# Decay weights, diagonal score sums and step order in the chunk output phase of the Fourier/SSD block

A Trainium2 kernel in Tile, reviewed for correctness before it was run.

## The reference

~~~python
import math
import jax, jax.numpy as jnp
from jax import lax
import numpy as np
D_MODEL = 1024
BATCH = 1
SEQ = 2048
DEPTH = 1
GRID_W = 64
CTX_LEN = 256
D_MIX = D_MODEL
F_WIDTH = D_MIX // 4
N_FGROUPS = 4
FGROUP_DIM = F_WIDTH // N_FGROUPS
SSD_WIDTH = D_MIX - F_WIDTH
SSD_HEAD_DIM = 64
SSD_HEADS = SSD_WIDTH // SSD_HEAD_DIM
SSD_GROUPS = 4
HEADS_PER_GROUP = SSD_HEADS // SSD_GROUPS
D_STATE = 128
BC_WIDTH = SSD_GROUPS * D_STATE
CONV_DIM = SSD_WIDTH + 2 * BC_WIDTH
D_CONV = 7
CHUNK = 128
XBC_OFF = F_WIDTH + SSD_WIDTH
IN_WIDTH = XBC_OFF + CONV_DIM + 2 * SSD_HEADS
D_FF = -(-8 * D_MODEL // (3 * 256)) * 256
N_MOD = 6
EPS = 1e-6
kernel_name = 'fourier_ssd_hybrid_prefix_block'
def rms_norm(x, g):
    xf = x.astype(jnp.float32)
    y = xf * lax.rsqrt(jnp.mean(xf * xf, axis=-1, keepdims=True) + EPS)
    return (y * g.astype(jnp.float32)).astype(x.dtype)
def modulate(h, shift, scale):
    return h * (1 + scale) + shift
def conv_rows(u, w, bias, rows, row_len):
    b, L, ch = u.shape
    half = D_CONV // 2
    up = jnp.pad(u.reshape(b, rows, row_len, ch), ((0, 0), (0, 0), (half, half), (0, 0)))
    out = bias
    for k in range(D_CONV):
        out = out + up[:, :, k:k + row_len, :] * w[:, k]
    return out.reshape(b, L, ch)
def fourier_mix(u):
    b, L, _ = u.shape
    ug = u.reshape(b, L, N_FGROUPS, FGROUP_DIM).astype(jnp.float32)
    yf = jnp.fft.fft2(ug, axes=(1, 3), norm='ortho').real
    return yf.reshape(b, L, F_WIDTH).astype(u.dtype)
def ssd_scan(xdt, dA, Bm, Cm, h0, with_output):
    b, L = xdt.shape[:2]
    nc = L // CHUNK
    xq = xdt.reshape(b, nc, CHUNK, SSD_GROUPS, HEADS_PER_GROUP, SSD_HEAD_DIM)
    aq = dA.reshape(b, nc, CHUNK, SSD_GROUPS, HEADS_PER_GROUP)
    Bq = Bm.reshape(b, nc, CHUNK, SSD_GROUPS, D_STATE)
    Cq = Cm.reshape(b, nc, CHUNK, SSD_GROUPS, D_STATE)
    a_cs = jnp.cumsum(aq, axis=2)
    a_end = a_cs[:, :, -1]
    st = jnp.einsum('bcsgn,bcsgr,bcsgrp->bcgrpn', Bq, jnp.exp(a_end[:, :, None] - a_cs), xq)
    def step(h, inp):
        s_c, a_c = inp
        return jnp.exp(a_c)[..., None, None] * h + s_c, h
    h_fin, h_in = lax.scan(step, h0, (jnp.moveaxis(st, 1, 0), jnp.moveaxis(a_end, 1, 0)))
    if not with_output:
        return None, h_fin
    h_in = jnp.moveaxis(h_in, 0, 1)
    seg = a_cs[:, :, :, None] - a_cs[:, :, None]
    lower = jnp.tril(jnp.ones((CHUNK, CHUNK), dtype=bool))[:, :, None, None]
    decay = jnp.exp(jnp.where(lower, seg, -jnp.inf))
    scores = jnp.einsum('bcqgn,bcsgn->bcqsg', Cq, Bq)
    y_diag = jnp.einsum('bcqsg,bcqsgr,bcsgrp->bcqgrp', scores, decay, xq)
    y_off = jnp.einsum('bcqgn,bcgrpn,bcqgr->bcqgrp', Cq, h_in, jnp.exp(a_cs))
    return (y_diag + y_off).reshape(b, L, SSD_HEADS, SSD_HEAD_DIM), h_fin
def ssd_direction(xs, Bm, Cm, dt_raw, dt_bias, a_log, h0, with_output):
    b, L, _ = xs.shape
    dt = jax.nn.softplus(dt_raw.astype(jnp.float32) + dt_bias.astype(jnp.float32))
    dA = dt * -jnp.exp(a_log.astype(jnp.float32))
    xdt = xs.reshape(b, L, SSD_HEADS, SSD_HEAD_DIM) * dt[..., None]
    return ssd_scan(xdt, dA, Bm.reshape(b, L, SSD_GROUPS, D_STATE),
                    Cm.reshape(b, L, SSD_GROUPS, D_STATE), h0, with_output)
def ssd_bidir(xs, Bm, Cm, dt_raw, dt_bias, a_log, h0_fwd, h0_bwd, with_output):
    flip = lambda t: jnp.flip(t, axis=1)
    y_f, h_f = ssd_direction(xs, Bm, Cm, dt_raw[..., :SSD_HEADS], dt_bias[0], a_log[0], h0_fwd, with_output)
    y_b, h_b = ssd_direction(flip(xs), flip(Bm), flip(Cm), flip(dt_raw[..., SSD_HEADS:]),
                             dt_bias[1], a_log[1], h0_bwd, with_output)
    y = y_f + flip(y_b) if with_output else None
    return y, h_f, h_b
def mixer_inputs(h, w_in, conv_w, conv_b, rows, row_len, full):
    p = h @ (w_in if full else w_in[:, XBC_OFF:])
    if full:
        u_f, z, rest = p[..., :F_WIDTH], p[..., F_WIDTH:XBC_OFF], p[..., XBC_OFF:]
    else:
        u_f, z, rest = None, None, p
    xbc = jax.nn.silu(conv_rows(rest[..., :CONV_DIM], conv_w, conv_b, rows, row_len))
    dt_raw = rest[..., CONV_DIM:]
    xs = xbc[..., :SSD_WIDTH]
    Bm = xbc[..., SSD_WIDTH:SSD_WIDTH + BC_WIDTH]
    Cm = xbc[..., SSD_WIDTH + BC_WIDTH:]
    return u_f, z, xs, Bm, Cm, dt_raw
def mixer_output(u_f, z, xs, y, d_skip, g_ssd, w_out):
    b, L, _ = xs.shape
    y = y + xs.reshape(b, L, SSD_HEADS, SSD_HEAD_DIM) * d_skip[:, None]
    y = y.reshape(b, L, SSD_WIDTH).astype(xs.dtype)
    y = rms_norm(y * jax.nn.silu(z), g_ssd)
    return jnp.concatenate([fourier_mix(u_f), y], axis=-1) @ w_out
def swiglu(h, w_gate, w_up, w_down):
    return (jax.nn.silu(h @ w_gate) * (h @ w_up)) @ w_down
def setup_inputs(seed: int = 0) -> dict:
    key = jax.random.key(seed)
    ks = jax.random.split(key, 24)
    nrm = lambda k, shape, fan_in: jax.random.normal(k, shape, jnp.float32) * fan_in ** -0.5
    gain = lambda k, n: 1.0 + 0.05 * jax.random.normal(k, (DEPTH, n), jnp.float32)
    dt0 = jnp.exp(jax.random.uniform(ks[10], (DEPTH, 2, SSD_HEADS), jnp.float32)
                  * (math.log(0.1) - math.log(0.001)) + math.log(0.001))
    return {
        'x': jax.random.normal(ks[0], (BATCH, SEQ, D_MODEL), jnp.float32),
        'c': jax.random.normal(ks[1], (BATCH, D_MODEL), jnp.float32),
        'ctx': jax.random.normal(ks[2], (BATCH, CTX_LEN, D_MODEL), jnp.float32),
        'c_ctx': jax.random.normal(ks[3], (D_MODEL,), jnp.float32),
        'w_ada': nrm(ks[4], (DEPTH, D_MODEL, N_MOD * D_MODEL), D_MODEL),
        'b_ada': 0.01 * jax.random.normal(ks[5], (DEPTH, N_MOD * D_MODEL), jnp.float32),
        'g_pre_mix': gain(ks[6], D_MODEL),
        'g_post_mix': gain(ks[7], D_MODEL),
        'g_pre_ffn': gain(ks[8], D_MODEL),
        'g_post_ffn': gain(ks[9], D_MODEL),
        'w_in': nrm(ks[11], (DEPTH, D_MODEL, IN_WIDTH), D_MODEL),
        'conv_w': nrm(ks[12], (DEPTH, CONV_DIM, D_CONV), D_CONV),
        'conv_b': 0.01 * jax.random.normal(ks[13], (DEPTH, CONV_DIM), jnp.float32),
        'dt_bias': dt0 + jnp.log(-jnp.expm1(-dt0)),
        'a_log': jnp.log(jax.random.uniform(ks[14], (DEPTH, 2, SSD_HEADS), jnp.float32, 1.0, 16.0)),
        'd_skip': 1.0 + 0.1 * jax.random.normal(ks[15], (DEPTH, SSD_HEADS), jnp.float32),
        'g_ssd': gain(ks[16], SSD_WIDTH),
        'w_out': nrm(ks[17], (DEPTH, D_MIX, D_MODEL), D_MIX),
        'w_gate': nrm(ks[18], (DEPTH, D_MODEL, D_FF), D_MODEL),
        'w_up': nrm(ks[19], (DEPTH, D_MODEL, D_FF), D_MODEL),
        'w_down': nrm(ks[20], (DEPTH, D_FF, D_MODEL), D_FF),
    }
def reference(x, c, ctx, c_ctx, w_ada, b_ada, g_pre_mix, g_post_mix, g_pre_ffn, g_post_ffn,
              w_in, conv_w, conv_b, dt_bias, a_log, d_skip, g_ssd, w_out, w_gate, w_up, w_down):
    b = x.shape[0]
    rows = x.shape[1] // GRID_W
    ctx_len = ctx.shape[1]
    h0 = jnp.zeros((b, SSD_GROUPS, HEADS_PER_GROUP, SSD_HEAD_DIM, D_STATE), jnp.float32)
    for l in range(DEPTH):
        keep_ctx = l + 1 < DEPTH
        mx = (jax.nn.silu(c) @ w_ada[l] + b_ada[l])[:, None, :]
        sm_x, cm_x, gm_x, sf_x, cf_x, gf_x = jnp.split(mx, N_MOD, axis=-1)
        mc = jax.nn.silu(c_ctx) @ w_ada[l] + b_ada[l]
        sm_c, cm_c, gm_c, sf_c, cf_c, gf_c = jnp.split(mc, N_MOD, axis=-1)
        hc = modulate(rms_norm(ctx, g_pre_mix[l]), sm_c, cm_c)
        uf_c, z_c, xs_c, B_c, C_c, dt_c = mixer_inputs(hc, w_in[l], conv_w[l], conv_b[l], 1, ctx_len, keep_ctx)
        y_c, hf_c, hb_c = ssd_bidir(xs_c, B_c, C_c, dt_c, dt_bias[l], a_log[l], h0, h0, keep_ctx)
        hx = modulate(rms_norm(x, g_pre_mix[l]), sm_x, cm_x)
        uf_x, z_x, xs_x, B_x, C_x, dt_x = mixer_inputs(hx, w_in[l], conv_w[l], conv_b[l], rows, GRID_W, True)
        y_x, _, _ = ssd_bidir(xs_x, B_x, C_x, dt_x, dt_bias[l], a_log[l], hf_c, hb_c, True)
        x = x + gm_x * rms_norm(mixer_output(uf_x, z_x, xs_x, y_x, d_skip[l], g_ssd[l], w_out[l]), g_post_mix[l])
        hx2 = modulate(rms_norm(x, g_pre_ffn[l]), sf_x, cf_x)
        x = x + gf_x * rms_norm(swiglu(hx2, w_gate[l], w_up[l], w_down[l]), g_post_ffn[l])
        if keep_ctx:
            out_c = mixer_output(uf_c, z_c, xs_c, y_c, d_skip[l], g_ssd[l], w_out[l])
            ctx = ctx + gm_c * rms_norm(out_c, g_post_mix[l])
            hc2 = modulate(rms_norm(ctx, g_pre_ffn[l]), sf_c, cf_c)
            ctx = ctx + gf_c * rms_norm(swiglu(hc2, w_gate[l], w_up[l], w_down[l]), g_post_ffn[l])
    return x
_drawn_inputs = setup_inputs
def setup_inputs(seed=0):
    import zlib
    import numpy as np
    out = dict(_drawn_inputs(seed))
    spreads = {}
    factors = {'ctx': 5.439, 'c_ctx': 3.494, 'b_ada': 3.351, 'conv_b': 8.0, 'd_skip': 27.769}
    for name, (base, spread) in spreads.items():
        noise = np.random.default_rng([zlib.crc32(name.encode()), seed]).standard_normal(out[name].shape)
        drawn = base * np.exp(spread * noise) if base else spread * noise
        out[name] = __import__('jax').numpy.asarray(drawn.astype(out[name].dtype))
    for name, factor in factors.items():
        out[name] = (out[name] * factor).astype(out[name].dtype)
    return out
~~~

## The kernel before

This version passed the check below.

Parts that the change does not touch are left out, as marked.

~~~python
import heapq
import math
from contextlib import ExitStack
from types import SimpleNamespace
import numpy as np
import concourse.bass as bass
import concourse.tile as tile
from concourse import mybir
from concourse._compat import with_exitstack
F32 = mybir.dt.float32
F32R = mybir.dt.float32r
BF16 = mybir.dt.bfloat16
I32 = mybir.dt.int32
AF = mybir.ActivationFunctionType
ALU = mybir.AluOpType
PSUM = bass.MemoryType.PSUM
DRAM = bass.MemoryType.DRAM
P = 128
D = 1024
KD = D // P
SEQ = 2048
CTX = 256
NCH = SEQ // P
HALF = 1024
ROW = 64
UF0, Z0, X0, B0, C0, DT0 = 0, 256, 1024, 1792, 2304, 2816
XB, BB, CB, ZB = 6, 4, 4, 6
NH = 12
HD = 64
NG = 4
HPG = 3
GW = HPG * HD
DFF = 2816
NF = DFF // P
EPS = 1e-6
# ... lines 36 to 131 left out
def fourier_ssd_block(ctx, tc, a):
    nc = tc.nc
    pace = Pace()
    V, S, G, T = (Paced(e, n, pace) for e, n in
# ... lines 136 to 147 left out
    cp = ctx.enter_context(tc.tile_pool(name="cp", bufs=1))
    sm = ctx.enter_context(tc.tile_pool(name="sm", bufs=1))
    dp = ctx.enter_context(tc.tile_pool(name="dp", bufs=1, space=DRAM))
    pms = ExitStack()
    pm = pms.enter_context(tc.tile_pool(name="pm", bufs=2, space=PSUM))
    ap = ctx.enter_context(tc.tile_pool(name="ap", bufs=2))
    wp = ctx.enter_context(tc.tile_pool(name="wp", bufs=2))
    gs = ExitStack()
    cq = gs.enter_context(tc.tile_pool(name="cq", bufs=1))
    g_ = gs.enter_context(tc.tile_pool(name="g", bufs=2))
    pxs = ExitStack()
    px = pxs.enter_context(tc.tile_pool(name="px", bufs=2, space=PSUM))
    def mm():
        return pm.tile([P, 2, 512], F32, tag="mm", name="mm")
    def pair():
        return px.tile([P, 2, 512], F32, tag="y", name="y", bufs=1)
    def bank():
        return px.tile([P, 512], F32, tag="a", name="a")
    def act(slot, dt=F32R, shape=(P, KD, 512)):
        return ap.tile(list(shape), dt, tag=slot, name="act" + slot)
    def scratch(name, shape):
        return dp.tile(shape, F32, tag=name, name=name)
    def wload(src, shape):
        raw = wp.tile(shape, F32, tag="raw", name="raw", bufs=4)
        dma(raw, src)
        return raw
    def wparts(raw, shape, engine=V, first=None, pool=wp, tags=("hi", "lo")):
        hi = pool.tile(shape, F32R, tag=tags[0], name="hi")
        (first.tensor_copy if first else S.copy)(hi, raw)
        lo = pool.tile(shape, F32R, tag=tags[1], name="lo")
# ... lines 178 to 181 left out
    def rsqrt_steps(ssq, n, scale, out):
        ms = sm.tile([P, n], F32, tag="rq_ms", name="rq_ms", bufs=4)
        V.tensor_scalar(ms, ssq, scale, EPS, ALU.mult, ALU.add)
        yield
        y = sm.tile([P, n], F32, tag="rq_y", name="rq_y", bufs=7)
# ... lines 187 to 199 left out
    ident = cp.tile([P, P], F32, name="ident")
    put(ident, a["k_c"][:, 0:P])
    kc = cq.tile([P, 2 * P + 24 + 256], F32, name="kc")
# ... lines 203 to 205 left out
    ones = cp.tile([P, P], F32, name="ones")
    V.memset(ones, 1.0)
    mhalf = cp.tile([P, 4], F32, name="mhalf")
    V.memset(mhalf, -0.5)
    def load_rows(pool, src, tags=("xt",) * 4):
        xt = []
        for t, rows in enumerate(src):
            xx = pool.tile([P, D], F32, tag=tags[t], name="xt", bufs=4 if tags[t] == "xt" else 2)
# ... lines 214 to 216 left out
    def norm_steps(pool, xt, junk="v"):
        n = len(xt)
        ssq = pool.tile([P, 4], F32, tag="ssq", name="ssq")
        for t in range(n):
            jk = pool.tile([P, D], BF16, tag=junk, name="junk")
# ... lines 222 to 229 left out
    def modulate_steps(pool, xt, hi, lo, scol, shcol, psum, tags=("v",), share=False, ks=range(KD)):
        n = len(xt)
        w = n * P
        for k in ks:
# ... lines 234 to 236 left out
            v = pool.tile([P, 512], F32, tag=tags[k % len(tags)], name="v")
# ... lines 238 to 247 left out
    crow = g_.tile([16, P], F32, tag="v", name="crow")
# ... lines 249 to 254 left out
    ccol = cp.tile([P, 16], F32, name="ccol")
    V.tensor_copy(ccol, pt[:, 0:16])
    ccol2 = ccol.rearrange("p (j k) -> p k j", j=2)
    vrow = g_.tile([44, P], F32, tag="v", name="vrow")
# ... lines 259 to 262 left out
    aneg = cp.tile([P, 24], F32, name="aneg")
    put(aneg, a["a_log"].rearrange("l d h -> (l d h)").partition_broadcast(P))
    vcol = cp.tile([P, 44], F32, name="vcol")
    gpre, gssd, convb, bcol = vcol[:, 0:8], vcol[:, 8:14], vcol[:, 14:28], vcol[:, 28:44]
    c32 = g_.tile([P, KD, 32], F32, tag="lh", name="c32", bufs=1)
# ... lines 268 to 273 left out
    mcs = cp.tile([P, 2, 16], F32, name="mcs")
# ... lines 275 to 296 left out
    def ada_steps():
        for i in range(4):
            acc = g_.tile([P, D], F32, tag="adacc", name="adacc", bufs=1)
            for kb in range(KD):
                wa = wp.tile([P, D], F32, tag="raw", name="adaw", bufs=4)
# ... lines 302 to 312 left out
            br = wp.tile([1, D], F32, tag="raw", name="br", bufs=4)
# ... lines 314 to 320 left out
            if i != 1:
                gr = wp.tile([1, D], F32, tag="raw", name="gr", bufs=4)
# ... lines 323 to 329 left out
    lda = cq.tile([P, NCH, 24], F32, name="lda")
    eacs = cq.tile([P, NCH, 24], F32, name="eacs")
    dtb1 = cq.tile([P, NCH, NH], F32, name="dtb1")
    scs = cq.tile([P, NCH + 2, 24], F32, name="scs")
    hdec = cq.tile([P, NCH + 2, 24], F32, name="hdec")
# ... lines 335 to 361 left out
    def dt_section(acts, sec):
# ... lines 363 to 374 left out
        sb = g_.tile([48, HALF], F32, tag="tok", name="dt_sb")
        S.copy(sb[:, 0 : nch * P], ps[0:48].rearrange("p a b -> p (a b)")[:, 0 : nch * P])
        dtp = g_.tile([P, 6, 192], F32, tag="dtp", name="dtp", bufs=1)
# ... lines 378 to 427 left out
        if sec < 2:
# ... lines 429 to 435 left out
            at = g_.tile([96, 2, P], F32, tag="v", name="dt_at")
            for i in range(2):
                T.transpose(pt[0:96, i * P : (i + 1) * P], ac[:, i * 96 : (i + 1) * 96], ident)
            V.tensor_copy(at.rearrange("r i q -> r (i q)"), pt[0:96, 0 : 2 * P])
            dma(acs_d[sec].rearrange("(i r) q -> r i q", i=2), at)
    convs = []
    def conv(ps, n, row, j, res):
        long = n == HALF
        u = g_.tile([P, n], F32, tag="u" if long else "l_cT", name="u")
        convs.append(u)
        S.copy(u, ps[:, 0:n])
        acc = g_.tile([P, n], F32, tag="acc" if long else "sc", name="acc")
        S.activation(acc, ps[:, 0:n], AF.Identity, bias=convb[:, j : j + 1], scale=convw[:, j, 3:4])
        yield
        ur = u.rearrange("p (r c) -> p r c", c=row)
        ar = acc.rearrange("p (r c) -> p r c", c=row)
        for k in (2, 4, 1, 5, 0, 6):
# ... lines 453 to 459 left out
            yield
        convs.pop(0)
        S.activation(acc, acc, AF.Silu)
        res.append(acc)
        yield 1.5
    def to_tokens(acc, n, dst, j):
        nt = n // P
        st = g_.tile([P, HALF], F32, tag="tok", name="tok")[:, 0:n]
        for t0 in range(0, nt, 4):
            m = min(4, nt - t0)
            pt = bank()
            for t in range(m):
                T.transpose(pt[:, t * P : (t + 1) * P], acc[:, (t0 + t) * P : (t0 + t + 1) * P], ident)
            S.copy(st[:, t0 * P : (t0 + m) * P], pt[:, 0 : m * P])
            yield 0.6
        put(dst.rearrange("t p c -> p t c")[:, :, j * P : (j + 1) * P], st.rearrange("p (t c) -> p t c", c=P))
    def column_block(kind, j, sec, ps):
        n = CTX if sec == 2 else HALF
# ... lines 478 to 490 left out
        elif kind == "z":
            sz = g_.tile([P, HALF], F32, tag="tok", name="sz")
# ... lines 493 to 495 left out
        elif kind == "u":
            uf = g_.tile([P, HALF], F32, tag="tok", name="uf")
# ... lines 498 to 500 left out
    def hb(t, n=HD):
        return t.unsqueeze(2).to_broadcast([P, t.shape[1], n])
    def heads(t):
        return t.rearrange("p (h e) -> p h e", e=HD)
    def weighted(ci, d, xt):
        xd = g_.tile([P, NH * HD], F32, tag="xd", name="xd", bufs=1)
# ... lines 507 to 528 left out
    def new_h():
        return g_.tile([P, NH * HD], F32, tag="h", name="h")
    hstate = {"f": None, "b": None}
    hbfin_d = scratch("hbfin", [P, NH * HD])
    def load_tok(c):
        sec, i = (2, c - NCH) if c >= NCH else divmod(c, 8)
        xt = g_.tile([P, NH * HD], F32, tag="l_x", name="l_x")
        dma(xt, xtok_d[sec][i])
        bt = g_.tile([P, BB * P], F32, tag="l_b", name="l_b")
        dma(bt, btok_d[sec][i])
        return xt, bt
    def scan_steps(sec):
        if sec == 2:
# ... lines 542 to 548 left out
            h = g_.tile([P, NH * HD], F32, tag="dtp", name="hc", bufs=1)
# ... lines 550 to 557 left out
        for c in range(c0, end):
# ... lines 559 to 563 left out
            h = new_h()
            xd = yield from chunk_state(c, 0, xd, toks.pop(c)[1], hstate["f"], h, ahead)
            hstate["f"] = h
        if end < c0 + 8:
# ... lines 568 to 586 left out
    def fourier_steps():
        tt = act("B", F32, (P, 4, 4, 256))
        wk = act("B", F32, (P, 4, 4, 256))
        for fb in range(2):
# ... lines 591 to 594 left out
            for j in range(4):
# ... lines 596 to 604 left out
                for ps_ in ((1, 2), (3,)) if j else ():
                    turned = []
                    for i, p in enumerate(ps_):
                        th = -2 * math.pi * j * p / 16
                        xx, tm, tn = tt[:, p, j, :], wk[:, 3, 2 * i, :], wk[:, 3, 2 * i + 1, :]
                        S.activation(tm, xx, AF.Copy, scale=0.0 if j * p == 4 else math.cos(th))
                        S.copy(tn, xx)
                        turned.append((xx, tm, tn, math.sin(th)))
                    yield from spare()
                    for xx, tm, tn, ci in turned:
                        V.scalar_tensor_tensor(xx[:, 0:P], tn[:, P : 2 * P], -ci, tm[:, 0:P], ALU.mult, ALU.add)
                        V.scalar_tensor_tensor(xx[:, P : 2 * P], tn[:, 0:P], ci, tm[:, P : 2 * P], ALU.mult, ALU.add)
                    yield
            fo = wk[:, 0:2].rearrange("p a b c -> p (a b c)")
            fov = fo.rearrange("p (l q r) -> p r q l", q=4, r=4)
            for p in range(4):
                kf = g_.tile([P, 4, 2, P], F32, tag="xt", name="kf", bufs=4)
                dma(kf, a["k_f"][:, p])
                gg = g_.tile([P, 4, 256], F32, tag="xt", name="gg", bufs=4)
# ... lines 624 to 656 left out
    def split(bi, *engines, **where):
        if bi in wraw:
            wq[bi] = wparts(wraw.pop(bi), [P, KD, P], *engines, **where)
        yield
    PAIRS = ((3, 2), (1, 0))
    NJ = NF // 2
    GATE_UP = (w_gate, w_up)
# ... lines 664 to 678 left out
    def weight_block(j, m, i):
# ... lines 680 to 683 left out
        if i in (1, 3) and key not in sums:
            s1, s2 = (ta[0].tile([P, 4, P], F32, tag="ws", name="ws", bufs=3) for _ in range(2))
# ... lines 686 to 692 left out
        s = ta[0].tile([P, 4, P], F32, tag="ws", name="ws", bufs=3)
        if i == 2:
            G.tensor_tensor(s, a11, a21, op=ALU.subtract)
        else:
            G.tensor_tensor(s, quad(j, m, 0, 1), sums.pop(key)[1], op=ALU.subtract)
        return s
    ta = []
    def make(kind, p, j, m, i):
# ... lines 701 to 704 left out
        w = wp.tile([P, 2, 4, P], F32R, tag=("hi", "lo")[pos[1] % 2], name="wa")
# ... lines 706 to 712 left out
    ORDER = ((1, 2, 6, 7, 4, 5, 3), (1, 6, 7, 4, 5, 3, 2))
    PIECE = {1: 0, 2: 1, 4: 2, 5: 3, 6: 4, 7: 5, 3: 6}
    SHARE = (("A", (11, 0), (11, 1)), ("A", (21, 0), (21, 1)), ("q", (11, 2), (22, 2)), ("B", (21, 2), (12, 2)),
# ... lines 716 to 719 left out
    def qslot(shape, dt=F32):
        return ff.p3.tile(list(shape), dt, tag="q", name="slot")
# ... lines 722 to 732 left out
    def hidden_loads(ahead):
        while hpos[0] < min(hpos[1] + ahead + 1, 14 * ((NJ + 1) // 2)):
# ... lines 735 to 737 left out
            raw = wp.tile([P, 2, 512], F32, tag="raw", name="hraw", bufs=4)
# ... lines 739 to 741 left out
    def down_parts(p, i, f):
# ... lines 743 to 746 left out
        def temp():
            return ta[0].tile([P, 512], F32, tag="ws", name="wt", bufs=3)
# ... lines 749 to 764 left out
        w = wp.tile([P, 2, 512], F32R, tag=("hi", "lo")[pos[1] % 2], name="wd")
# ... lines 766 to 769 left out
        h = ta[0].tile([P, 2, 512], F32R, tag=tag, name="hd", bufs=bufs)
# ... lines 771 to 777 left out
    def next_w():
        fetch(4)
        pos[0] += 1
        return ready.pop(pos[0] - 1)
    x2_d = [scratch(f"x2{c}", [P, D]) for c in range(NCH)]
    mcol = cp.tile([P, 16], F32, name="mcol")
    wo_hi, wo_lo, hs = [], [], {}
    ordered = {mybir.EngineType.PE, mybir.EngineType.DVE, mybir.EngineType.Activation, mybir.EngineType.Pool}
    def chunk_loads(c, fourier=True):
        ch = SimpleNamespace(c=c)
# ... lines 788 to 790 left out
        ch.hf = g_.tile([P, NH * HD], F32, tag="lh", name="l_h", bufs=1)
        dma(ch.hf, hin_d[c])
        ch.bT = g_.tile([P, BB, P], F32, tag="v", name="l_bT")
        dma(ch.bT, bT_d[s].rearrange("g n q -> n g q")[:, :, cs])
        ch.cT = g_.tile([P, CB, P], F32, tag="l_cT", name="l_cT")
        dma(ch.cT, cT_d[s].rearrange("g n q -> n g q")[:, :, cs])
        off = g_.tile([P, D], F32, tag="u", name="off")
# ... lines 798 to 805 left out
    def gate_load(ch):
        s, i = divmod(ch.c, 8)
        src = szT_d[s].rearrange("j f q -> f j q")[:, :, i * P : (i + 1) * P]
        ch.sz = g_.tile([P, ZB, P], F32, tag="tok", name="l_sz")
        if last_sz:
            dma(ch.sz[:, 0 : ZB - 1, :], src[:, 0 : ZB - 1, :])
            S.copy(ch.sz[:, ZB - 1, :], last_sz.pop()[:, i * P : (i + 1) * P])
        else:
            dma(ch.sz, src)
    def decay_loads(ch):
        s, i = divmod(ch.c, 8)
        av = acs_d[s][i * 24 : (i + 1) * 24].rearrange("(d h) q -> d h q", d=2)
        ch.ab = []
        for g in range(NG):
            ab = g_.tile([P, 2, HPG, P], F32, tag="xt", name="ab", bufs=4)
            for d in range(2):
                dma(ab[:, d], av[d, g * HPG : (g + 1) * HPG].partition_broadcast(P))
            ch.ab.append(ab)
    def fourier_split(ch):
        ch.yh = wp.tile([P, KD, P], F32R, tag="hi", name="yh")
        ch.yl = wp.tile([P, KD, P], F32R, tag="lo", name="yl")
# ... lines 827 to 834 left out
    def scores(ch):
        ps = bank()
        for g in range(NG):
            T.matmul(ps[:, g * P : (g + 1) * P], ch.bT[:, g, :], ch.cT[:, g, :], start=True, stop=True)
        yield
        ch.sc = g_.tile([P, NG, P], F32, tag="sc", name="sc")
        S.copy(ch.sc.rearrange("p g q -> p (g q)"), ps)
        ch.dg = g_.tile([P, NG, P], F32, tag="v", name="dg")
        G.tensor_tensor(ch.dg, ch.sc, ident.unsqueeze(1).to_broadcast([P, NG, P]), op=ALU.mult)
    def state_terms(ch):
        ch.offb = g_.tile([P, NH * HD], F32, tag="adacc", name="offb", bufs=1)
        def products(out, h, hh):
# ... lines 847 to 859 left out
        V.tensor_tensor(ch.offb.rearrange("p (a h e) -> p a h e", a=2, e=HD),
                        ps[:, :, 0 : 2 * GW].rearrange("p a (h e) -> p a h e", e=HD),
                        eacs[:, ch.c, NH:].rearrange("p (a h) -> p a h", a=2).unsqueeze(3).to_broadcast([P, 2, 6, HD]),
                        op=ALU.mult)
        yield
# ... lines 865 to 872 left out
                V.tensor_tensor(hv, hv, ps[:, 0 : 2 * GW], op=ALU.add)
                yield
    def skip_terms(ch):
        ds = g_.tile([P, NG], F32, tag="ds", name="ds")
        V.reduce_sum(ds, ch.dg, axis=mybir.AxisListType.X)
        dq = g_.tile([P, NH], F32, tag="dq", name="dq")
        V.tensor_tensor(dq.rearrange("p (g r) -> p g r", r=HPG), dtb1[:, ch.c, :].rearrange("p (g r) -> p g r", r=HPG),
                        ds.unsqueeze(2).to_broadcast([P, NG, HPG]), op=ALU.mult)
        V.tensor_tensor(dq, dq, dsk, op=ALU.add)
        yield
        G.tensor_tensor(ch.off, ch.off, ch.offb, op=ALU.add)
        G.tensor_tensor(heads(ch.offb), heads(ch.xt), hb(dq), op=ALU.mult)
        G.tensor_tensor(ch.off, ch.off, ch.offb, op=ALU.add)
    def decay_shift(ch, g):
        for d in range(2):
            for r in range(HPG):
                e = d * NH + g * HPG + r
                S.activation(ch.ab[g][:, d, r, :], ch.ab[g][:, d, r, :], AF.Identity, bias=lda[:, ch.c, e : e + 1])
    def decay_pick(ch, g):
        w = ch.ab[g][:, 1]
        V.copy_predicated(w, tri[0].bitcast(I32).unsqueeze(1).to_broadcast([P, HPG, P]), ch.ab[g][:, 0])
        S.activation(w, w, AF.Exp)
    def decay_scores(ch, g):
        w = ch.ab[g][:, 1]
        V.tensor_tensor(w, w, ch.sc[:, g, :].unsqueeze(1).to_broadcast([P, HPG, P]), op=ALU.mult)
    def weights(ch):
        decay_shift(ch, 0)
        yield
        for g in range(NG):
            if g + 1 < NG:
                decay_shift(ch, g + 1)
            decay_pick(ch, g)
            yield
            if g > 0:
                decay_scores(ch, g - 1)
                yield
        decay_scores(ch, NG - 1)
        yield
    def outputs_mm(ch):
        ch.yT = pair().rearrange("p a b -> p (a b)")
        for j in range(XB):
            T.matmul(ch.yT[:, j * P : (j + 1) * P], ch.off[:, j * P : (j + 1) * P], ident, start=j % 4 == 0, stop=False, is_transpose=True)
        for h in range(NH):
            T.matmul(ch.yT[(h % 2) * HD : (h % 2 + 1) * HD, (h // 2) * P : (h // 2 + 1) * P],
                     ch.xt[:, h * HD : (h + 1) * HD], ch.ab[h // HPG][:, 1, h % HPG, :],
                     start=False, stop=h in (6, 7, NH - 2, NH - 1))
    def gate(ch):
        ch.yg = g_.tile([P, ZB, P], F32, tag="acc", name="yg")
# ... lines 921 to 923 left out
    def gate_split(ch):
        V.tensor_tensor(ch.yl[:, 2:, :], ch.yg, ch.yh[:, 2:, :].bitcast(F32), op=ALU.subtract)
        ch.sq = ch.off.rearrange("p (j q) -> p j q", j=ZB)
        S.activation(ch.sq, ch.yg, AF.Square)
    def square_sums(ch):
        sq = ch.sq
        V.tensor_tensor(sq[:, 0:3], sq[:, 0:3], sq[:, 3:6], op=ALU.add)
        V.tensor_tensor(sq[:, 0], sq[:, 0], sq[:, 1], op=ALU.add)
        V.tensor_tensor(sq[:, 0], sq[:, 0], sq[:, 2], op=ALU.add)
    def out_mm(ps, ch, ks, n, of=None):
        of = of or ks
# ... lines 935 to 942 left out
    def fourier_out(ch):
        if ch.c > 0:
            ch.o = wp.tile([P, D], F32, tag="raw", name="o", bufs=4)
        S.copy(ch.o, ch.pf.rearrange("p a b -> p (a b)"))
    def group_norm(ch):
        ps = bank()
        T.matmul(ps[:, 0:1], ch.sq[:, 0], ones[:, 0:1], start=True, stop=True)
        ch.r1 = []
        return rsqrt_steps(ps[:, 0:1], 1, 1.0 / (NH * HD), ch.r1)
    def mix_out(ch, pool=g_, tag="v"):
        V.scalar_tensor_tensor(ch.o, ch.py.rearrange("p a b -> p (a b)"), ch.r1[0], ch.o, ALU.mult, ALU.add)
        jk = pool.tile([P, D], BF16, tag=tag, name="jk", bufs=2 if pool is g_ else 4)
        sq = sm.tile([P, 1], F32, tag="sq1", name="sq1", bufs=2)
        S.activation(jk, ch.o, AF.Square, accum_out=sq)
        ch.r2 = []
        return rsqrt_steps(sq, 1, 1.0 / D, ch.r2)
    def mix_scale(ch):
        V.scalar_tensor_tensor(ch.o, ch.o, ch.r2[0], hs["gmix"], ALU.mult, ALU.mult)
    def residual_load(ch):
        if ch.c > 1:
            ch.xr = wp.tile([P, D], F32, tag="raw", name="xr", bufs=4) if ch.c > 2 else g_.tile([P, D], F32, tag="acc", name="xr")
# ... lines 964 to 967 left out
    def tile_norm(t, pair, xf, pool, tag, bufs):
        r, q = divmod(t, 4)
        xn = pool.tile([P, D], F32, tag=tag, name="xn", bufs=bufs)
        dma(xn, x2_d[4 * pair[r] + 3 - q])
        sq = sm.tile([P, 1], F32, tag="sq2", name="sq2", bufs=2)
        jk = xf[r][:, :, (3 - q) * P : (4 - q) * P]
        yield
        S.activation(jk, xn.rearrange("p (k q) -> p k q", k=KD), AF.Square, accum_out=sq)
        yield
        yield
        yield
        rs = []
        for _ in rsqrt_steps(sq, 1, 1.0 / D, rs):
            yield
        V.tensor_scalar(xn, xn, rs[0], None, ALU.mult)
        normed[t] = xn
    def tile_modulate(t, xn, xf, psum, n):
        r, q = divmod(t, 4)
        out = xf[r][:, :, (3 - q) * P : (4 - q) * P]
        for kk in range(0, KD, n):
            ps = psum()
            for k in range(n):
                T.transpose(ps[:, k * P : (k + 1) * P], xn[:, (kk + k) * P : (kk + k + 1) * P], ident)
            yield
            for k in range(n):
                S.activation(out[:, kk + k, :], ps[:, k * P : (k + 1) * P], AF.Identity,
                             bias=mcol[:, kk + k : kk + k + 1], scale=mcol[:, 8 + kk + k : 9 + kk + k])
    normed = {}
    def norms():
        for t in sorted(k for k in prep if k != "tn"):
            steps(prep[t], 1)
        steps(prep.get("tn", idle), 1)
    EARLY = 1
    TILE_AT = (13, 12, 10, 9, 7, 6, 4, 3)
    prep = {}
    last_sz = []
    def chunk_front(ch):
# ... lines 1005 to 1011 left out
    def chunk_step(c, ch, nx, pv, ppv):
# ... lines 1013 to 1015 left out
        if nx:
            decay_loads(nx)
            gate_load(nx)
        r2 = mix_out(pv) if pv else idle
        w = st = sk = score = idle
        if nx:
            score = scores(nx)
            next(score)
            w, st, sk = weights(nx), state_terms(nx), skip_terms(nx)
        steps(score)
        gate(ch)
        gate_split(ch)
        if ppv:
            mix_scale(ppv)
            residual(ppv, G if nx else V)
        steps(r2, 2)
        fourier_mm(ch)
        steps(w, 1)
        fourier_out(ch)
        steps(r2, 2)
        for i in range(4):
            steps(st, 1)
            if i == 1:
                steps(sk, 1)
            steps(r2, 1)
            norms()
        steps(sk)
        for _ in range(2):
            steps(w, 1)
            steps(st, 1)
            norms()
        square_sums(ch)
        ch.py = mm()
        out_mm(ch.py, ch, range(2, KD), 0)
        md = idle
        if c + 2 in TILE_AT:
            t = TILE_AT.index(c + 2)
            steps(prep.pop(t))
            md = tile_modulate(t, normed.pop(t), xf, lambda: mm().rearrange("p a b -> p (a b)"), KD)
            next(md)
        out_mm(ch.py, ch, range(2, 2 + EARLY), 1, range(2, KD))
        r1 = group_norm(ch)
        if pv:
            residual_load(pv)
        steps(w, 1)
        steps(r2, 2)
        steps(w, 1)
        for _ in range(6):
            steps(r1, 2)
            steps(w, 1)
            steps(r2, 1)
            norms()
        steps(r1)
        steps(r2)
        if nx:
            fourier_split(nx)
        steps(md)
        if c in TILE_AT:
            t = TILE_AT.index(c)
            prep[t] = tile_norm(t, PAIRS[0], xf, *((wp, "raw", 4) if t % 2 else (g_, "acc", 2)))
            next(prep[t])
        out_mm(ch.py, ch, range(2 + EARLY, KD), 1, range(2, KD))
    def last_step(ch, pv, ppv):
        outputs_mm(ch)
        gate(ch)
        gate_split(ch)
        r2 = mix_out(pv)
        square_sums(ch)
        mix_scale(ppv)
# ... lines 1085 to 1088 left out
        out_mm(ch.py, ch, range(2, KD), 0)
        r1 = group_norm(ch)
        feed_forward(ch, pv)
        steps(r1)
        steps(r2)
        out_mm(ch.py, ch, range(2, KD), 1)
    def wo_load(n, kp):
        raw = wp.tile([P, 2, 512], F32, tag="raw", name="wo", bufs=4)
        dma(raw, w_out[2 * kp * P : 2 * (kp + 1) * P, n * 512 : (n + 1) * 512].rearrange("(k p) c -> p k c", p=P))
        return raw
    def load_wo(n, slot):
        wo_hi.append(act(slot))
        wo_lo.append(act(slot))
        for kp in range(KD // 2):
            raw = wo_raw.pop(0) if n else wo_load(n, kp)
            for kk in range(2):
                k = 2 * kp + kk
# ... lines 1106 to 1109 left out
                yield
        if n == 0:
            wo_raw.extend(wo_load(1, kp) for kp in range(KD // 2))
    wo_raw = []
    def begin_outputs():
        hs["b"] = new_h()
        dma(hs["b"], hbfin_d)
    def post_mix_rows():
        hs["gmix"] = g_.tile([P, D], F32, tag="dtp", name="gmix", bufs=1)
        dma(hs["gmix"], mods_d[0].rearrange("a d -> (a d)").partition_broadcast(P))
        mr = g_.tile([16, P], F32, tag="v", name="mr")
        dma(mr[0:8, :], mods_d[1].rearrange("a (k p) -> (a k) p", p=P))
        dma(mr[8:16, :], mods_d[2].rearrange("a (k p) -> (a k) p", p=P))
        pt = bank()
        T.transpose(pt[:, 0:16], mr, ident[0:16, 0:16])
        V.tensor_copy(mcol, pt[:, 0:16])
    pend = []
# ... lines 1127 to 1137 left out
    with tc.manual_schedule(engines=ordered):
        mrow = g_.tile([P, 256], F32, tag="l_b", name="mrow")
        nm0 = norm_steps(g_, xt0, "sc")
        steps(nm0, 2)
        for kb in range(4):
            ada_block(0, kb)
            if kb == 1:
                pt = bank()
                T.transpose(pt[:, 0:44], vrow, ident[0:44, 0:44])
                V.tensor_copy(vcol, pt[:, 0:44])
        steps(nm0)
        wide = [g_.tile([P, 2, 512], F32, tag=tag, name="xT", bufs=1) for tag in ("dtp", "adacc")]
        xT = [w[:, i, :] for w in wide for i in range(2)]
        xT += [g_.tile([P, 512], F32, tag=tag, name="xT", bufs=bufs) for tag, bufs in (("xd", 1), ("h", 2), ("h", 2), ("l_x", 2))]
        for k in range(KD):
            ps = bank()
            for t in range(4):
                T.transpose(ps[:, t * P : (t + 1) * P], xt0[t][:, k * P : (k + 1) * P], ident)
            (S.copy if k % 2 else V.tensor_copy)(xT[k], ps)
            for kb in {0: (4, 5), 2: (6,), 3: (7,)}.get(k, ()):
                ada_block(0, kb)
            if k == 3:
# ... lines 1160 to 1167 left out
        dtraw = g_.tile([P, KD, 24], F32, tag="l_x", name="dtraw")
        dma(dtraw, w_in[:, :, DT0 : DT0 + 24])
        dma(kc, a["k_c"][:, P:])
        convw = cq.tile([P, 14, 7], F32, name="convw")
        dma(convw, a["conv_w"].rearrange("l (j p) k -> p (l j) k", p=P))
        dtb = cq.tile([P, 24], F32, name="dtb")
        dma(dtb, a["dt_bias"].rearrange("l d h -> (l d h)").partition_broadcast(P))
        dsk = cq.tile([P, NH], F32, name="dsk")
        want(6)
        dma(dsk, a["d_skip"].rearrange("l h -> (l h)").partition_broadcast(P))
        def modulate0(k):
            v = g_.tile([P, 512], F32, tag=("v", "l_cT")[k % 2], name="v")
            S.activation(v, xT[k], AF.Identity, bias=shc[:, 0, k : k + 1], scale=scc[:, 0, k : k + 1])
            V.tensor_copy(hi0[:, k], v)
            (G if k % 2 else V).tensor_tensor(lo0[:, k], v, hi0[:, k].bitcast(F32), op=ALU.subtract)
        pz = [mm(), mm()]
        nm1, nm2 = norm_steps(g_, xt1, "sc"), norm_steps(g_, xt2, "sc")
        for bi in first:
            for k in range(4):
# ... lines 1187 to 1193 left out
                project_step(pz[bi % 2], wq[bi], acts[0][0], bi // 2, k)
                for kb in {1: (0, 1), 2: (2,), 3: (3,), 4: (4,), 5: (5,), 6: (6,), 7: (7,)}.get(q, ()):
                    ada_block(1, kb)
                if q == 7:
                    mrow = g_.tile([P, 256], F32, tag="l_b", name="mrow")
# ... lines 1199 to 1203 left out
                if q == 6:
                    S.activation(aneg, aneg, AF.Exp)
                    V.tensor_scalar(aneg, aneg, -1.0, None, ALU.mult)
        w48 = g_.tile([P, KD, 48], F32R, tag="lh", name="w48", bufs=1)
# ... lines 1208 to 1212 left out
        (a01, m01), (a02, m02) = modulated(0, xt1, "B", *how), modulated(2, xt2, "C", *how)
        acts[0].append(a01)
        acts[2] = [a02]
        def gates(bi, i):
            sz = g_.tile([P, 512], F32, tag="l_b", name="sz")
# ... lines 1218 to 1253 left out
        def section_chain(i, slot_free):
            xt = load_rows(g_, section_rows(1, i))
            yield 7.0
            yield from norm_steps(g_, xt, "sc")
            yield from when(slot_free, ())
            hi, lo = act("CA"[i]), act("CA"[i])
            acts[1].append((hi, lo, 512))
            chain = [pace.start(modulate_steps(g_, xt, hi, lo, scc[:, 0, :], shc[:, 0, :], bank, ("v",), True, range(o, KD, 2)))
                     for o in range(2)]
# ... lines 1263 to 1277 left out
        def late_steps():
            fourier_load(pend[0])
            decay_loads(pend[0])
            late.append(pace.start(load_wo(0, "B"), 4.0))
            yield from when(lambda: hasattr(pend[0], "sc"), weights(pend[0]))
        late = []
        acts[1] = []
# ... lines 1285 to 1287 left out
        while bi < nblk:
# ... lines 1289 to 1321 left out
            if bi == plain[-3]:
# ... lines 1323 to 1325 left out
                begin_outputs()
                pend.append(chunk_loads(NCH - 1, False))
                front = pace.start(chunk_front(pend[0]), 5.0)
                wts = pace.start(when(lambda: fnet.done, late_steps()), 1.0)
            if bi == plain[-2]:
                pace.hurry = True
            if bi == plain[-1]:
                pace.due()
                pace.drain(fnet, front, wts)
                pace.drain(*late)
                wo1 = load_wo(1, "C")
            if after(bi, 1) == first1:
                ps = project(wq.pop(bi), acts[sec], lambda: begun.update({1: True}))
            elif bi == plain[-1]:
                ps = project(wq.pop(bi), acts[sec], beside=wo1)
            else:
                ps = project(wq.pop(bi), acts[sec])
            finish_block(bi, ps)
            if kind == "x" and j == XB - 1:
                scan[sec] = pace.start(when(lambda sec=sec: settled("xB", sec), scan_steps(sec)), 8.0)
            bi += 1
        fourier_split(pend[0])
        pace.window = None
        pace.drain(chains[plain[-1]], chains[plain[-2]])
        prep["tn"] = wo1
        post_mix_rows()
        xf = [act("A", F32) for _ in range(2)]
        ch, pv, ppv = pend[0], None, None
# ... lines 1354 to 1356 left out
        def feed_forward(ch, pv):
            gs.close()
            ff.p3 = ctx.enter_context(tc.tile_pool(name="p3", bufs=3, reuse_waits="tile"))
            ta.append(ctx.enter_context(tc.tile_pool(name="ta", bufs=2, reuse_waits="tile")))
# ... lines 1361 to 1366 left out
            rows = ff.p3.tile([P, 4, D], F32, tag="q", name="rows")
# ... lines 1368 to 1370 left out
            residual_load(ch)
            fourier_out(ch)
            fetch(2)
            xs0.sum(3)
# ... lines 1375 to 1377 left out
        def slot(i=None):
            tag = "qBCBqqC"[turn[0] % 7 if i is None else i]
            turn[0] += i is None
            if tag == "q":
                return ff.p3.tile([P, 2, 4, 512], F32R, tag="q", name="slot")
            return act(tag, F32R, (P, 2, 4, 512))
        def mbank(tag="m"):
            return ff.pac.tile([P, 512], F32, tag=tag, name="m" + tag, bufs=3 if tag == "m" else 1)
# ... lines 1386 to 1388 left out
        class Blocks:
# ... lines 1390 to 1393 left out
            def sum(self, i):
# ... lines 1395 to 1397 left out
                elif i == 1:
                    self.t2 = [self.pool.tile([P, 2, 512], F32, tag=self.tag, name="t2") for _ in range(2)]
# ... lines 1400 to 1418 left out
        def gate_up(p, blocks, step, last):
            late = idle
            for j in range(NJ):
                apart = p == 0 and j == 0
# ... lines 1423 to 1427 left out
                sg = None
                st = [SimpleNamespace() for _ in range(2)]
                for m, i in sequence(p, j):
                    s = st[m]
                    if i in (1, 2, 3):
                        s.b = getattr(s, "b", {})
                        s.b[i] = mbank()
                    ps = b1[m] if i in (0, 4) else s.b[{5: 2, 6: 3}.get(i, i)]
                    w, x = next_w(), blocks.slots[i]
                    for k in range(4):
# ... lines 1438 to 1440 left out
                    if i in (3, 4) and m == 0 and sg is None:
                        sg = [ta[0].tile([P, 2, 512], F32, tag="sg", name="sg", bufs=3) for _ in range(2)]
                    if i == 0:
                        s.u2 = ta[0].tile([P, 512], F32, tag="u", name="u2", bufs=4)
# ... lines 1445 to 1447 left out
                    elif i == 2:
                        s.u3 = ta[0].tile([P, 512], F32, tag="u", name="u3", bufs=4)
                        V.tensor_tensor(s.u3, s.u2, ps, op=ALU.add)
                    else:
# ... lines 1452 to 1458 left out
                        else:
# ... lines 1460 to 1463 left out
                            else:
                                c = u if i != 5 else ta[0].tile([P, 512], F32, tag="u", name="c", bufs=4)
# ... lines 1466 to 1476 left out
        def hidden(p, j, sg, last):
            (a11, a21), (a12, a22) = ((sg[r][:, 0], sg[r][:, 1]) for r in range(2))
            s = ta[0].tile([P, 4, 512], F32, tag="hs", name="hs", bufs=1)
# ... lines 1480 to 1499 left out
        ff.pac = pas.enter_context(tc.tile_pool(name="pac", bufs=1, space=PSUM, reuse_waits="tile"))
        xs0 = ff.x
        def prepare():
            for t in range(8):
                for _ in tile_norm(t, PAIRS[1], xf1, ta[0], "xt", 2):
                    yield
                yield
                for _ in tile_modulate(t, normed.pop(t), xf1, lambda: mbank("t"), 4):
                    pass
                yield
        pre = [idle]
        def beside():
            steps(pre[0], 2)
# ... lines 1513 to 1541 left out
        steps(run, 1)
        r2 = mix_out(pv, ta[0], "u")
        steps(r2, 3)
        xs0.parts(6)
        steps(run, 1)
        steps(r2)
        mix_scale(pv)
        residual(pv, V)
# ... lines 1550 to 1564 left out
    pb = ctx.enter_context(tc.tile_pool(name="pb", bufs=8, space=PSUM, reuse_waits="tile"))
    gffn = [ta[0].tile([P, 512], F32, tag="u", name="gffn", bufs=4) for _ in range(2)]
# ... lines 1567 to 1569 left out
    def squares(src, sq, t, n):
        jk = ta[0].tile([P, 512], BF16, tag="u", name="jk", bufs=4)
        S.activation(jk, src, AF.Square, accum_out=sq[:, t, n : n + 1])
    def rows_load(p, r):
        ff.x2 = act("C", F32, (P, 4, D))
# ... lines 1575 to 1577 left out
    def finish(p, r, o, sq):
        ss = ta[0].tile([P, 4], F32, tag="fss", name="fss", bufs=2)
        V.tensor_tensor(ss, sq[:, :, 0], sq[:, :, 1], op=ALU.add)
        rs = []
        for _ in rsqrt_steps(ss, 4, 1.0 / D, rs):
            yield
        for t in range(4):
            for n in range(2):
                oh = o[:, t, half[n]]
                V.scalar_tensor_tensor(oh, oh, rs[0][:, t : t + 1], gffn[n], ALU.mult, ALU.mult)
                G.tensor_tensor(oh, oh, ff.x2[:, t, half[n]], op=ALU.add)
                yield
        b = PAIRS[p][r]
        dma(out_d[4 * b * P : 4 * (b + 1) * P, :].rearrange("(t p) d -> p t d", p=P), o)
    def finish_last(p, o, sq, acc):
        b = PAIRS[p][0]
        for t in range(4):
            sq1 = ta[0].tile([P, 1], F32, tag="fsq1", name="fsq1", bufs=4)
            jk = ta[0].tile([P, 512], BF16, tag="u", name="jk", bufs=4)
            S.activation(jk, acc[t], AF.Square, accum_out=sq1)
            ss = ta[0].tile([P, 1], F32, tag="fss1", name="fss1", bufs=4)
            V.tensor_tensor(ss, sq[:, t, 1:2], sq1, op=ALU.add)
            rq = []
            run = rsqrt_steps(ss, 1, 1.0 / D, rq)
            steps(run, 1)
            y = wp.tile([P, D], F32, tag="raw", name="y", bufs=4)
# ... lines 1604 to 1628 left out
    def down(p, prev):
# ... lines 1630 to 1632 left out
        for pos_, i in enumerate(order):
            begin, keep = i in (1, 6, 7, 5), i in (2, 4, 3)
            if begin:
                banks = [pb.tile([P, 512], F32, tag="b", name="b") for _ in range(4)]
# ... lines 1637 to 1657 left out
            steps(run)
            run = idle
            if i == 1:
                ff.o1 = qslot((P, 4, D))
                sq1, sq2 = (ta[0].tile([P, 4, 2], F32, tag="fsq", name="fsq", bufs=3) for _ in range(2))
# ... lines 1663 to 1693 left out
        return finish(p, 0, ff.o1, sq1)
    prev = idle
    for p in range(2):
        prev = down(p, prev)
_INS = ["x", "c", "ctx", "c_ctx", "w_ada", "b_ada", "g_pre_mix", "g_post_mix", "g_pre_ffn", "g_post_ffn", "w_in",
        "conv_w", "conv_b", "dt_bias", "a_log", "d_skip", "g_ssd", "w_out", "w_gate", "w_up", "w_down"]
def kernel(**inputs):
# ... lines 1701 to 1705 left out
    for name in _INS + list(consts):
        arr = np.ascontiguousarray(consts[name] if name in consts else inputs[name])
        arrays[f"in_{name}_dram"] = arr
        args[name] = nc.dram_tensor(f"in_{name}_dram", arr.shape, mybir.dt.from_np(arr.dtype), kind="ExternalInput").ap()
    args["out"] = nc.dram_tensor("out_0_dram", (1, SEQ, D), F32, kind="ExternalOutput").ap()
# ... lines 1711 to 1715 left out
~~~

## The change

The change shortens the per-chunk critical path of the mixer output phase. The decay exponential is fused with its per-partition bias, so ScalarE makes one pass over both directions and VectorE then picks the right triangle, with no second trip to ScalarE. The diagonal of the score matrix is summed straight from PSUM by `scalar_tensor_tensor` with an accumulator output, replacing a GpSimd multiply and a separate reduction. `chunk_step` is reordered to match: the norm chains run in one go, the rest of the second `w_out` half is loaded inside the first chunk, and `EARLY` rises to 4.

~~~diff
--- before.py
+++ after.py
@@ -838,10 +838,13 @@
             T.matmul(ps[:, g * P : (g + 1) * P], ch.bT[:, g, :], ch.cT[:, g, :], start=True, stop=True)
         yield
         ch.sc = g_.tile([P, NG, P], F32, tag="sc", name="sc")
         S.copy(ch.sc.rearrange("p g q -> p (g q)"), ps)
-        ch.dg = g_.tile([P, NG, P], F32, tag="v", name="dg")
-        G.tensor_tensor(ch.dg, ch.sc, ident.unsqueeze(1).to_broadcast([P, NG, P]), op=ALU.mult)
+        dg = g_.tile([P, NG, P], F32, tag="v", name="dg")
+        ch.ds = g_.tile([P, NG], F32, tag="ds", name="ds")
+        for g in range(NG):
+            V.scalar_tensor_tensor(dg[:, g], ps[:, g * P : (g + 1) * P], 1.0, ident, ALU.mult, ALU.mult,
+                                   accum_out=ch.ds[:, g : g + 1])
     def state_terms(ch):
         ch.offb = g_.tile([P, NH * HD], F32, tag="adacc", name="offb", bufs=1)
         def products(out, h, hh):
             for gg in range(2):
@@ -872,43 +875,36 @@
                 hv = hs["b"][:, hh * 2 * GW : (hh + 1) * 2 * GW]
                 V.tensor_tensor(hv, hv, ps[:, 0 : 2 * GW], op=ALU.add)
                 yield
     def skip_terms(ch):
-        ds = g_.tile([P, NG], F32, tag="ds", name="ds")
-        V.reduce_sum(ds, ch.dg, axis=mybir.AxisListType.X)
         dq = g_.tile([P, NH], F32, tag="dq", name="dq")
         V.tensor_tensor(dq.rearrange("p (g r) -> p g r", r=HPG), dtb1[:, ch.c, :].rearrange("p (g r) -> p g r", r=HPG),
-                        ds.unsqueeze(2).to_broadcast([P, NG, HPG]), op=ALU.mult)
+                        ch.ds.unsqueeze(2).to_broadcast([P, NG, HPG]), op=ALU.mult)
         V.tensor_tensor(dq, dq, dsk, op=ALU.add)
         yield
         G.tensor_tensor(ch.off, ch.off, ch.offb, op=ALU.add)
         G.tensor_tensor(heads(ch.offb), heads(ch.xt), hb(dq), op=ALU.mult)
         G.tensor_tensor(ch.off, ch.off, ch.offb, op=ALU.add)
-    def decay_shift(ch, g):
+    def decay_exp(ch, g):
         for d in range(2):
             for r in range(HPG):
                 e = d * NH + g * HPG + r
-                S.activation(ch.ab[g][:, d, r, :], ch.ab[g][:, d, r, :], AF.Identity, bias=lda[:, ch.c, e : e + 1])
+                S.activation(ch.ab[g][:, d, r, :], ch.ab[g][:, d, r, :], AF.Exp, bias=lda[:, ch.c, e : e + 1])
     def decay_pick(ch, g):
-        w = ch.ab[g][:, 1]
-        V.copy_predicated(w, tri[0].bitcast(I32).unsqueeze(1).to_broadcast([P, HPG, P]), ch.ab[g][:, 0])
-        S.activation(w, w, AF.Exp)
+        V.copy_predicated(ch.ab[g][:, 1], tri[0].bitcast(I32).unsqueeze(1).to_broadcast([P, HPG, P]), ch.ab[g][:, 0])
     def decay_scores(ch, g):
         w = ch.ab[g][:, 1]
         V.tensor_tensor(w, w, ch.sc[:, g, :].unsqueeze(1).to_broadcast([P, HPG, P]), op=ALU.mult)
     def weights(ch):
-        decay_shift(ch, 0)
+        decay_exp(ch, 0)
         yield
         for g in range(NG):
             if g + 1 < NG:
-                decay_shift(ch, g + 1)
+                decay_exp(ch, g + 1)
             decay_pick(ch, g)
             yield
-            if g > 0:
-                decay_scores(ch, g - 1)
-                yield
-        decay_scores(ch, NG - 1)
-        yield
+            decay_scores(ch, g)
+            yield
     def outputs_mm(ch):
         ch.yT = pair().rearrange("p a b -> p (a b)")
         for j in range(XB):
             T.matmul(ch.yT[:, j * P : (j + 1) * P], ch.off[:, j * P : (j + 1) * P], ident, start=j % 4 == 0, stop=False, is_transpose=True)
@@ -973,14 +969,11 @@
         jk = xf[r][:, :, (3 - q) * P : (4 - q) * P]
         yield
         S.activation(jk, xn.rearrange("p (k q) -> p k q", k=KD), AF.Square, accum_out=sq)
         yield
-        yield
-        yield
-        rs = []
-        for _ in rsqrt_steps(sq, 1, 1.0 / D, rs):
-            yield
-        V.tensor_scalar(xn, xn, rs[0], None, ALU.mult)
+        rs = rsqrt_cols(sq, 1, 1.0 / D)
+        yield
+        V.tensor_scalar(xn, xn, rs, None, ALU.mult)
         normed[t] = xn
     def tile_modulate(t, xn, xf, psum, n):
         r, q = divmod(t, 4)
         out = xf[r][:, :, (3 - q) * P : (4 - q) * P]
@@ -993,12 +986,11 @@
                 S.activation(out[:, kk + k, :], ps[:, k * P : (k + 1) * P], AF.Identity,
                              bias=mcol[:, kk + k : kk + k + 1], scale=mcol[:, 8 + kk + k : 9 + kk + k])
     normed = {}
     def norms():
-        for t in sorted(k for k in prep if k != "tn"):
+        for t in sorted(prep):
             steps(prep[t], 1)
-        steps(prep.get("tn", idle), 1)
-    EARLY = 1
+    EARLY = 4
     TILE_AT = (13, 12, 10, 9, 7, 6, 4, 3)
     prep = {}
     last_sz = []
     def chunk_front(ch):
@@ -1021,31 +1013,30 @@
         if nx:
             score = scores(nx)
             next(score)
             w, st, sk = weights(nx), state_terms(nx), skip_terms(nx)
+        gate(ch)
         steps(score)
-        gate(ch)
         gate_split(ch)
+        steps(r2)
         if ppv:
             mix_scale(ppv)
             residual(ppv, G if nx else V)
-        steps(r2, 2)
         fourier_mm(ch)
+        steps(wo_rest.pop() if wo_rest else idle)
+        fourier_out(ch)
         steps(w, 1)
-        fourier_out(ch)
-        steps(r2, 2)
-        for i in range(4):
-            steps(st, 1)
-            if i == 1:
-                steps(sk, 1)
-            steps(r2, 1)
-            norms()
+        steps(st, 2)
+        steps(sk, 1)
+        norms()
+        steps(st, 1)
         steps(sk)
-        for _ in range(2):
-            steps(w, 1)
-            steps(st, 1)
-            norms()
+        steps(w, 1)
+        steps(st, 1)
+        steps(w, 1)
+        steps(st)
         square_sums(ch)
+        steps(w, 2)
         ch.py = mm()
         out_mm(ch.py, ch, range(2, KD), 0)
         md = idle
         if c + 2 in TILE_AT:
@@ -1056,18 +1047,12 @@
         out_mm(ch.py, ch, range(2, 2 + EARLY), 1, range(2, KD))
         r1 = group_norm(ch)
         if pv:
             residual_load(pv)
-        steps(w, 1)
-        steps(r2, 2)
-        steps(w, 1)
-        for _ in range(6):
-            steps(r1, 2)
-            steps(w, 1)
-            steps(r2, 1)
-            norms()
+        steps(w, 2)
         steps(r1)
-        steps(r2)
+        steps(w)
+        norms()
         if nx:
             fourier_split(nx)
         steps(md)
         if c in TILE_AT:
@@ -1109,9 +1094,9 @@
                                        ALU.mult, ALU.subtract)
                 yield
         if n == 0:
             wo_raw.extend(wo_load(1, kp) for kp in range(KD // 2))
-    wo_raw = []
+    wo_raw, wo_rest = [], []
     def begin_outputs():
         hs["b"] = new_h()
         dma(hs["b"], hbfin_d)
     def post_mix_rows():
@@ -1346,9 +1331,9 @@
             bi += 1
         fourier_split(pend[0])
         pace.window = None
         pace.drain(chains[plain[-1]], chains[plain[-2]])
-        prep["tn"] = wo1
+        wo_rest.append(wo1)
         post_mix_rows()
         xf = [act("A", F32) for _ in range(2)]
         ch, pv, ppv = pend[0], None, None
         gate_load(ch)
~~~

## The check

The check is the build for the chip, then a run in the instruction-level simulator with its race detector on. The run must end, and the outputs must be finite and agree with the reference within bounds. The ways it can end:

A. it passes
B. a data race: two accesses to the same memory (SBUF, PSUM or DRAM) that nothing orders, a PSUM bank conflict among them
C. a semaphore race: a wait that different increments can meet, or an increment or clear that is not ordered with a wait and can change what the wait sees
D. deadlock or hang: instructions wait on each other for ever, whether the build finds the cycle, the simulator stops, or the run times out
E. NaN or inf turns up in an output or on the way
F. wrong values: finite, but they differ from the reference by more than the check allows
G. a read of memory that was never written or still holds another tile's data, or an access out of bounds
H. the build refuses the kernel: no space, an operand or instruction that the hardware rules do not allow, or a check of the builder such as low-precision accumulation
I. the chip stops the program with an error

## The review, before the run

**Decay weights (numerics): the least trusted place.** The old order was `AF.Identity` with bias `lda`, then `copy_predicated`, then `Exp`. Exp saw only the causal triangle, where the argument is at most about log dt. The new line `S.activation(ch.ab[g][:, d, r, :], ch.ab[g][:, d, r, :], AF.Exp, bias=lda[...])` exponentiates the whole 128×128 square for both directions, before `decay_pick`.

In the wrong triangle the argument is the positive sum of |dA| between two tokens, plus log dt.
- The normalised, modulated input has per-token variance of about 1.36, so `dt_raw` has sigma of about 1.16 and E[exp] is about 2.
- dt0 is log-uniform in 0.001..0.1 and A is uniform in 1..16.
- With dt0 = 0.05 and A = 12, one chunk sums to roughly 128 × 0.1 × 12 ≈ 150. fp32 exp overflows near 88.7.
- Allowing for log dt, overflow needs A·dt0 above roughly 0.4. About one in seven of the 24 direction/head pairs meets that, so at least one almost surely does.

Infinity is therefore written into `ab`. Dataflow discards it: `copy_predicated` overwrites the wrong half of `ab[:, 1]`, and the bad half of `ab[:, 0]` is never copied. No inf·0 reaches `decay_scores`, so the final output should be finite. The open question is whether the run tolerates a non-finite instruction result on the way. No visible line clamps it. The old order paid an extra Exp pass per group, and avoiding this overflow is the clear reason to do so.

**Diagonal sums.** `ps` is the only PSUM input and `ident` is in SBUF. This respects the limit of one PSUM tensor input on a Vector instruction stated in the Trainium skill, "PSUM — Partial Sum Buffer". Four fp32 accumulators fill all four columns of `ch.ds` before `skip_terms` reads them. `dg` is written and never read, which is harmless. The accumulator must add rather than reuse `op1`; this is a small risk.

**PSUM bank of `scores`.** T writes it, then S.copy and V both read it. The framework orders same-bank accesses within a tile. The bank frees after the V reads, and the later "a" allocations keep their order.

**Slots "v", "ds", "sc", "acc".** First-write order is unchanged for bT, jk and dg. Of these slots, `gate(ch)` moving ahead of `steps(score)` touches only "acc". `ds` has two slots.

**Slots "raw" (4).** At the fullest point `o(pv)`, `o(ch)`, `xr(pv)` and one odd-tile `xn` are live, which makes four. `residual(ppv)` still precedes `fourier_out(ch)`. Finishing `wo1` before `fourier_out` frees raw slots earlier than before.

**`w_out` second half.** `steps(wo_rest.pop() ...)` completes it before `out_mm(..., range(2, 2 + EARLY), 1, ...)` needs k = 2..5. `fourier_mm` still comes first, as in the passing version.

**Step counts.** `weights` yields 1 + 8 = 9 times. The new schedule takes 1+1+1+2+2, then `steps(w)` drains it. `steps(st)` also drains. The second half of `skip_terms` now runs after three state steps rather than four. `offb` must be written by then. The old six-step total and the two trailing hv yields bound this, but the early yields are not shown.

**`tile_norm`.** `steps(prep.pop(t))` still exhausts it before `normed.pop(t)`. `prep` now holds only integer keys, so `sorted(prep)` is safe. In the feed-forward phase `prepare` advances faster, which could meet an unreleased slot earlier; this is a modest deadlock risk. `rsqrt_cols` is outside the shown text and must already exist.

**Semaphores and races.** No manual increments or waits appear in the changed lines; the framework orders these accesses.

Chances: A 31%, B 2%, C 1%, D 8%, E 48%, F 4%, G 2%, H 4%, I 0%.

Forecast: E.

## The result

The version produced NaN or inf.

~~~text
NonfiniteError: dt.float32@ab_5263_set+256:[[768, 128], [1, 128]]_acted has 2862 nonfinite elements, 17.46826171875%
~~~

## The repair

A later version passed the same check. Against the failing version:

~~~diff
--- before.py
+++ after.py
@@ -878,38 +878,43 @@
     def skip_terms(ch):
         dq = g_.tile([P, NH], F32, tag="dq", name="dq")
         V.tensor_tensor(dq.rearrange("p (g r) -> p g r", r=HPG), dtb1[:, ch.c, :].rearrange("p (g r) -> p g r", r=HPG),
                         ch.ds.unsqueeze(2).to_broadcast([P, NG, HPG]), op=ALU.mult)
         V.tensor_tensor(dq, dq, dsk, op=ALU.add)
         yield
         G.tensor_tensor(ch.off, ch.off, ch.offb, op=ALU.add)
         G.tensor_tensor(heads(ch.offb), heads(ch.xt), hb(dq), op=ALU.mult)
         G.tensor_tensor(ch.off, ch.off, ch.offb, op=ALU.add)
-    def decay_exp(ch, g):
+    def decay_shift(ch, g):
         for d in range(2):
             for r in range(HPG):
                 e = d * NH + g * HPG + r
-                S.activation(ch.ab[g][:, d, r, :], ch.ab[g][:, d, r, :], AF.Exp, bias=lda[:, ch.c, e : e + 1])
+                S.activation(ch.ab[g][:, d, r, :], ch.ab[g][:, d, r, :], AF.Identity, bias=lda[:, ch.c, e : e + 1])
     def decay_pick(ch, g):
-        V.copy_predicated(ch.ab[g][:, 1], tri[0].bitcast(I32).unsqueeze(1).to_broadcast([P, HPG, P]), ch.ab[g][:, 0])
+        w = ch.ab[g][:, 1]
+        V.copy_predicated(w, tri[0].bitcast(I32).unsqueeze(1).to_broadcast([P, HPG, P]), ch.ab[g][:, 0])
+        S.activation(w, w, AF.Exp)
     def decay_scores(ch, g):
         w = ch.ab[g][:, 1]
         V.tensor_tensor(w, w, ch.sc[:, g, :].unsqueeze(1).to_broadcast([P, HPG, P]), op=ALU.mult)
     def weights(ch):
-        decay_exp(ch, 0)
+        decay_shift(ch, 0)
         yield
         for g in range(NG):
             if g + 1 < NG:
-                decay_exp(ch, g + 1)
+                decay_shift(ch, g + 1)
             decay_pick(ch, g)
             yield
-            decay_scores(ch, g)
-            yield
+            if g > 0:
+                decay_scores(ch, g - 1)
+                yield
+        decay_scores(ch, NG - 1)
+        yield
     def outputs_mm(ch):
         ch.yT = pair().rearrange("p a b -> p (a b)")
         for j in range(XB):
             T.matmul(ch.yT[:, j * P : (j + 1) * P], ch.off[:, j * P : (j + 1) * P], ident, start=j % 4 == 0, stop=False, is_transpose=True)
         for h in range(NH):
             T.matmul(ch.yT[(h % 2) * HD : (h % 2 + 1) * HD, (h // 2) * P : (h // 2 + 1) * P],
                      ch.xt[:, h * HD : (h + 1) * HD], ch.ab[h // HPG][:, 1, h % HPG, :],
                      start=False, stop=h in (6, 7, NH - 2, NH - 1))
     def gate(ch):
~~~

## Which parts matter

Each of these was run through the same check:

- only the part of the repair at lines 891 to 893 (from `S.activation(ch.ab[g][:, d, r, :], ch.ab[g][:, d, r, :], AF.Exp, bias=`) of the failing version: passed the check

## Why

The fault is the moved exponential. The failing version runs `S.activation(ch.ab[g][:, d, r, :], ch.ab[g][:, d, r, :], AF.Exp, bias=lda[:, ch.c, e : e + 1])` over a full 128×128 block for each direction and head. Only afterwards does `decay_pick` choose the causal half with `copy_predicated`.

`decay_loads` broadcasts a row of cumulative decays across the partitions, and the bias carries the per-partition part. How `lda` is filled is left out. The reference forms `seg` and masks with `jnp.where(lower, seg, -jnp.inf)` before `jnp.exp`. In the wanted triangle the difference is at most zero. In the other triangle it is the positive sum of |dA| between two tokens, and fp32 exp overflows near 88.7.

The tool's message fits this in detail.
- The row step of 768 is the tile's 2 × 3 × 128 elements per partition. Counted in elements, the offset 256 is `d` = 0, `r` = 2: the forward direction, third head of its group.
- The suffix `_acted` fits an activation result, and the only activation the failing version's weight code applies to `ab` is this Exp.
- 2862 of 16384 elements is 17.47 %, well under the half that is acausal. If decay were even, a corner triangle of side 75 holds 75 × 76 / 2 = 2850 elements, so overflow starts at a distance of about 53 tokens.
- That is a mean |dA| of about 1.7 per token. It is plausible for A up to 16 and dt0 up to 0.1, with dt enlarged by `dt_raw`. This part is an estimate.

So the activation wrote infinity and the run stopped there.

The decisive run is the one with lines 891 to 893 alone, which passed. Those lines put `AF.Identity` back in the per-head activation and put `S.activation(w, w, AF.Exp)` after `copy_predicated`. Exp then reads only the picked values, the wanted half of each direction, where the argument cannot grow with distance. This removes the overflow itself and brings back the order the earlier passing version used.

The other lines of the repair are not needed. The rename from `decay_exp` to `decay_shift` changes nothing. Delaying `decay_scores` by one group in `weights` lies outside the passing part, so it is not needed for correctness.

The rest of the original change is not at fault either. The PSUM diagonal sums, `EARLY = 4`, the reordered `chunk_step` and the shortened `tile_norm` are all in the version that passed.

Three things stay open. The message does not name the group or the chunk. Whether the infinities would have reached an output is not shown, because the run ended at the intermediate. By the code, `copy_predicated` replaces the wrong half of `ab[:, 1]`, and the wrong half of `ab[:, 0]` is not copied and is used by no later line shown, so finite outputs are likely; not run.

## On a chip

Probably only the checker objects: by the code, the infinities lie in elements that `copy_predicated` overwrites or never copies, so no later product should see them. Nothing shown says how the chip's predicated copy treats an infinite value it does not select, or that ScalarE stops on one, so harmlessness there is an inference from dataflow.

## The review in hindsight

The review was right. The deciding step was the line "Exp saw only the causal triangle", followed by working out the argument in the other triangle from the reference's input distributions. It estimated about 150 for a fast head over one chunk against a limit near 88.7, and correctly added "Infinity is therefore written into `ab`." The tool named that tile.

The one real weakness is the 31 % left on a pass. It rested on "The open question is whether the run tolerates a non-finite instruction result on the way." With the overflow already judged almost sure, letter E covered exactly that event, so the forecast could have been firmer. The suspicions about `prepare`, slot counts and the accumulator output were all closed by the passing run of lines 891 to 893, which keeps those parts of the change.

## What to carry to other kernels

When an exponential is moved ahead of a mask or a select, work out its argument on the elements that the mask would have removed, using the real input ranges and the longest distance in the block. A masked-out difference of cumulative decays has the opposite sign and grows with distance, so it can overflow fp32 inside a single 128-token chunk. Discarding the bad half afterwards did not satisfy this simulator, which stopped on the intermediate itself; select first and exponentiate second.
